# A change to a kernel

A Trainium2 kernel in Tile for eight cores. Each change is traced through the code before it is run; then its result is given, and at the end why.

## The inputs

From the reference program:

~~~python
D_MODEL = 1024
BATCH = 1
SEQ = 256
DEPTH = 2
GRID_W = 64
N_FOURIER_GROUPS = 4
FOURIER_GROUP_DIM = D_MODEL // 8
FOURIER_WIDTH = N_FOURIER_GROUPS * FOURIER_GROUP_DIM
CHUNK = 128
N_GATE_GROUPS = 4
GATE_GROUP_DIM = D_MODEL // 8
GATE_WIDTH = N_GATE_GROUPS * GATE_GROUP_DIM
AB_IN_WIDTH = FOURIER_WIDTH + 2 * GATE_WIDTH
AB_OUT_WIDTH = FOURIER_WIDTH + GATE_WIDTH
HEAD_DIM = 128
N_HEADS = D_MODEL // HEAD_DIM
N_KV_HEADS = 2
KV_GROUP = N_HEADS // N_KV_HEADS
QKV_WIDTH = (N_HEADS + 2 * N_KV_HEADS) * HEAD_DIM
Q_BLOCK = 128
ROPE_THETA = 10000.0
ROPE_FREQS_PER_AXIS = HEAD_DIM // 4
D_FF = ((8 * D_MODEL // 3 + 255) // 256) * 256
EPS = 1e-6
N_EVEN = (DEPTH + 1) // 2
N_ODD = DEPTH // 2
kernel_name = "hybrid_fourier_gmlp_axial_gqa_macaron_encoder"
_drawn_inputs = setup_float32
def setup_float32(seed: int = 0) -> dict:
    key = jax.random.key(0)
    ks = jax.random.split(key, 24)
    f32 = jnp.float32
    def w(k, shape, fan_in):
        return jax.random.normal(k, shape, f32) * (fan_in ** -0.5)
    def gain(k, shape):
        return 1.0 + 0.02 * jax.random.normal(k, shape, f32)
    return {
        "x": jax.random.normal(ks[0], (BATCH, SEQ, D_MODEL), f32),
        "ffn1_norm": gain(ks[1], (DEPTH, D_MODEL)),
        "ffn1_w_gate": w(ks[2], (DEPTH, D_MODEL, D_FF), D_MODEL),
        "ffn1_w_up": w(ks[3], (DEPTH, D_MODEL, D_FF), D_MODEL),
        "ffn1_w_down": w(ks[4], (DEPTH, D_FF, D_MODEL), D_FF),
        "mix_norm": gain(ks[5], (DEPTH, D_MODEL)),
        "ab_w_in": w(ks[6], (N_EVEN, D_MODEL, AB_IN_WIDTH), D_MODEL),
        "ab_v_norm": gain(ks[7], (N_EVEN, N_GATE_GROUPS, GATE_GROUP_DIM)),
        "ab_w_s": w(ks[8], (N_EVEN, N_GATE_GROUPS, CHUNK, CHUNK), CHUNK),
        "ab_b_s": gain(ks[9], (N_EVEN, N_GATE_GROUPS, CHUNK)),
        "ab_w_out": w(ks[10], (N_EVEN, AB_OUT_WIDTH, D_MODEL), AB_OUT_WIDTH),
        "attn_w_qkv": w(ks[11], (N_ODD, D_MODEL, QKV_WIDTH), D_MODEL),
        "attn_q_norm": gain(ks[12], (N_ODD, HEAD_DIM)),
        "attn_k_norm": gain(ks[13], (N_ODD, HEAD_DIM)),
        "attn_w_o": w(ks[14], (N_ODD, N_HEADS * HEAD_DIM, D_MODEL), N_HEADS * HEAD_DIM),
        "ffn2_norm": gain(ks[15], (DEPTH, D_MODEL)),
        "ffn2_w_gate": w(ks[16], (DEPTH, D_MODEL, D_FF), D_MODEL),
        "ffn2_w_up": w(ks[17], (DEPTH, D_MODEL, D_FF), D_MODEL),
        "ffn2_w_down": w(ks[18], (DEPTH, D_FF, D_MODEL), D_FF),
        "final_norm": gain(ks[19], (D_MODEL,)),
    }
def setup_float32(seed=0):
    import zlib
    import numpy as np
    out = dict(_drawn_inputs(seed))
    spreads = {}
    factors = {'ffn1_norm': 4.815,
     'mix_norm': 3.323,
     'ab_v_norm': 7.763,
     'ab_b_s': 7.877,
     'attn_q_norm': 29.54,
     'attn_k_norm': 25.717,
     'ffn2_norm': 6.114,
     'final_norm': 8.028}
    for name, (base, spread) in spreads.items():
        noise = np.random.default_rng([zlib.crc32(name.encode()), seed]).standard_normal(out[name].shape)
        drawn = base * np.exp(spread * noise) if base else spread * noise
        out[name] = __import__('jax').numpy.asarray(drawn.astype(out[name].dtype))
    for name, factor in factors.items():
        out[name] = (out[name] * factor).astype(out[name].dtype)
    return out
def setup_inputs():
    return {k: jnp.asarray(v).astype(jnp.bfloat16) for k, v in setup_float32(0).items()}
~~~

## The kernel

This version passes the check below. Lines that stand in the diff are not repeated here, as marked.

~~~python
import numpy as np
import ml_dtypes
import concourse.bass as bass
import concourse.tile as tile
from concourse import mybir
ALL = ("core_a", "core_b", "hbm")
BF = mybir.dt.bfloat16
F32 = mybir.dt.float32
I32 = mybir.dt.int32
HF = mybir.dt.float16
ACT = mybir.ActivationFunctionType
ALU = mybir.AluOpType
AX = mybir.AxisListType
ENG = mybir.EngineType
P = 128
D = 1024
KT = 8
HS = 352
NS = 2
T = 256 // NS
TO = T // 8
W = KT * TO
EPS = 1e-6
PS = 1.0 / 64
RS_K, RS_S, RS_A, RS_B, RS_C = 1587601152.0, -4.41, 3.7265551576353593, 5.507511431433243, 4.880844425134606
def input_shard_spec():
    spec = {}
    for f in ("ffn1", "ffn2"):
        spec[f + "_w_gate"] = (None, None, ALL)
        spec[f + "_w_up"] = (None, None, ALL)
        spec[f + "_w_down"] = (None, ALL, None)
    spec["attn_w_o"] = (None, ALL, None)
    return spec
def _tables():
    hf, bf = np.float16, ml_dtypes.bfloat16
    ident = np.eye(P)
    perm = np.zeros((P, P))
    for i in range(0, P, 2):
        perm[i + 1, i] = -1.0
        perm[i, i + 1] = 1.0
    d = np.arange(128)
    ang = 2 * np.pi * np.outer(d, d) / 128
    cd, sd = np.cos(ang) / np.sqrt(128), np.sin(ang) / np.sqrt(128)
    percore = np.zeros((8, P, 128))
    for r in range(8):
        h = r % 2
        percore[r] = np.concatenate([cd[:, h * 64:h * 64 + 64], sd[:, h * 64:h * 64 + 64]], 1)
    s = np.arange(256)
    angs = 2 * np.pi * np.outer(s, s) / 256
    cs, ss = np.cos(angs) / 16, -np.sin(angs) / 16
    sel = np.tile(np.eye(16), (8, 1))
    small = np.concatenate([perm, sel], 1)
    big = np.concatenate([cs[:128], cs[128:], ss[:128], ss[128:]], 1)
    epsr = np.zeros((P, P), np.float32)
    epsr[0] = np.float32(EPS)
    epsr[0] = epsr[0].astype(bf)
    epsr[1] = np.float32(EPS) - epsr[0]
    identb = np.concatenate([ident, epsr], 1)
    rows, cols = s // 64, s % 64
    inv = 10000.0 ** (-np.arange(32, dtype=np.float32) / 32)
    a = np.concatenate([rows[:, None] * inv[None], cols[:, None] * inv[None]], 1)
    rope = np.concatenate([np.repeat(np.cos(a), 2, 1).T, np.repeat(np.sin(a), 2, 1).T], 1)
    return small.astype(hf), big.astype(hf), percore.astype(hf), rope.astype(np.float32), identb.astype(bf)
def kernel(tc, ins, outs):
    nc = tc.nc
    small_np, big_np, percore_np, rope_np, ident_np = _tables()
    small_d = nc.inline_tensor(small_np, name="small_tab")
    big_d = nc.inline_tensor(big_np, name="big_tab")
    percore_d = nc.inline_tensor(percore_np, name="percore_tab")
    rope_d = nc.inline_tensor(rope_np, name="rope_tab")
    ident_d = nc.inline_tensor(ident_np, name="ident_tab")
    pid = nc.sync.partition_id()
    grp = pid // 2
    kv = pid // 4
    dma = nc.sync.dma_start
    adma = nc.scalar.dma_start
    with (
        tc.sbuf_pool(name="const", bufs=1) as cp,
        tc.sbuf_pool(name="wts", bufs=1) as wp,
        tc.sbuf_pool(name="act", bufs=2) as ap,
        tc.sbuf_pool(name="comm", bufs=1) as mp,
        tc.psum_pool(name="ps", bufs=1) as ps,
    ):
        rs_send = [[mp.tile([P, D], HF, name=f"rss{i}_{s}") for s in range(NS)] for i in range(2)] * 3
        rs_recv = [[mp.tile([P, D], HF, name=f"rsr{i}_{s}") for s in range(NS)] for i in range(6)]
        ag_send = [[mp.tile([P, W], HF, name=f"ags{i}_{s}") for s in range(NS)] for i in range(2)] * 3
# ... lines 87 to 133 stand in the diff
        wout = wp.tile([P, D], BF, name="wout")
        wsr = wp.tile([P, P], BF, name="wsr")
        wsT = wp.tile([P, P], HF, name="wsT")
# ... lines 137 to 162 stand in the diff
        wo = wp.tile([P, D], BF, name="wo")
# ... lines 164 to 178 stand in the diff
        nc.vector.memset(ones_h[:], 1.0 / 128)
# ... lines 180 to 210 stand in the diff
        h0 = cp.tile([P, KT, 256], HF, name="h0")
        rr0 = cp.tile([P, 256], F32, name="rr0")
        x = [cp.tile([P, W], F32, name=f"x{s}") for s in range(NS)]
        qkcol = cp.tile([P, 2], F32, name="qkcol")
        def gain(idx):
            return gcol[:, idx * 8:(idx + 1) * 8]
# ... lines 217 to 224 stand in the diff
        ):
            sems = list(cc.sems)
            def a2a(dst, src):
                sem = sems.pop()
                inc = cc.remote_dma_broadcast_einops(dst, src, remote_sem=sem, rearrange="R (S p) f -> S (R p) f")
                cc.wait_inc(sem, inc, acquire=[dst])
            def gather(dst, src, pat="R p f -> S p R f"):
                sem = sems.pop()
                inc = cc.remote_dma_broadcast_einops(dst, src, remote_sem=sem, repeat=pat)
                cc.wait_inc(sem, inc, acquire=[dst])
            def h_of(i, s, k):
                return h0[:, k, s * T:(s + 1) * T] if i is None else ag_recv[i][:, s, :, k, :]
            def r_of(i, s, n):
                r = rr0[:, s * T:(s + 1) * T] if i is None else nr_recv[i][:, s].rearrange("p r t -> p (r t)")
                return r.unsqueeze(1).to_broadcast([P, n, T])
            def proj(i, s, dst, w):
                vw = dst if i is None else dst.rearrange("p (r t) -> p r t", r=8)
                for k in range(KT):
# ... lines 243 to 248 stand in the diff
                t = bank(tag, [512])
                for _ in range(n):
                    mm(t[:], lhsT=warmw[:, 0:128], rhs=warmw[:], start=True, stop=True)
            def start_t(c):
                tp = bank(f"pd{c}", [KT, 128], BF)
                for k in range(KT):
# ... lines 255 to 262 stand in the diff
                junk = ap.tile([P, D], HF, name="junk", bufs=1)
                A.activation(junk[:], xt[c][:], ACT.Square, accum_out=ssq[:])
                st["ssq", c] = ssq
            def start_h(c, k, n):
                V.tensor_tensor(h0[:, k:k + n, c * 128:(c + 1) * 128], st["tp", c][:, k:k + n, :],
                                gain(0)[:, k:k + n].unsqueeze(2).to_broadcast([P, n, 128]), ALU.mult)
            def start_n(c):
                ms = ap.tile([P, 1], F32, name="ms0")
                V.tensor_scalar(ms[:], st["ssq", c][:], 1.0 / D, EPS, ALU.mult, ALU.add)
                rstd = ap.tile([P, 1], F32, name="rstd0")
                rsqrt(rstd[:], ms[:], 1)
                dg = ap.tile([P, P], F32, name="dg")
                V.tensor_scalar(dg[:], identf[:], rstd[:], None, ALU.mult)
                st["dg", c] = dg
            def start_r(c):
                rb = bank("pd2", [P])
                mm(rb[:], lhsT=ones_f[:], rhs=st["dg", c][:], start=True, stop=True)
                A.copy(rr0[:, c * 128:(c + 1) * 128], rb[:])
            def gate(s, hi, w, part):
                lo, n = (0, 2) if part == "A" else (2, 1)
                pg = bank("pg" + part, [n, T])
                for m in range(n):
                    c = MC[lo + m]
                    proj(hi, s, pg[:, m, :], lambda k: w[0][:, k, c:c + 128])
                st["pg", s, part] = pg
            def gate_act(s, hi):
                t = ap.tile([P, 3, T], F32, name="tg")
                sg = ap.tile([P, 3, T], F32, name="sg")
                s2 = ap.tile([P, 3, T], F32, name="s2")
                parts = (("A", 0, 2), ("B", 2, 1))
                for p, lo, n in parts:
                    V.tensor_tensor(t[:, lo:lo + n, :], st["pg", s, p][:], r_of(hi, s, n), ALU.mult)
                    A.activation(sg[:, lo:lo + n, :], t[:, lo:lo + n, :], ACT.Silu)
                for p, lo, n in parts:
                    V.tensor_tensor(s2[:, lo:lo + n, :], sg[:, lo:lo + n, :], r_of(hi, s, n), ALU.mult)
                st["s2", s] = s2
                st["a", s] = ap.tile([P, 3, T], HF, name="a")
            def up(s, hi, w, m):
                if m != 1:
                    st["pu", s, m] = bank("puA" if m == 0 else "puB", [2 - m // 2, T])
                pu = st["pu", s, 0][:, m, :] if m < 2 else st["pu", s, 2][:, 0, :]
                c = MC[m]
                proj(hi, s, pu, lambda k: w[1][:, k, c:c + 128])
            def up_act(s, m, n):
                V.scalar_tensor_tensor(st["a", s][:, m:m + n, :], st["pu", s, m][:], PS, st["s2", s][:, m:m + n, :], ALU.mult, ALU.mult)
            def send(i, s, terms, scale=None):
                out = rs_send[i][s]
                for b, (c, n) in enumerate(((0, 512), (512, 256), (768, 256))):
                    pd = bank(f"pd{b}", [n])
                    for z, (lhsT, w) in enumerate(terms):
                        mm(pd[:], lhsT=lhsT, rhs=w[:, c:c + n], start=z == 0, stop=z == len(terms) - 1)
                    o = out[:, c:c + n]
                    if b == 1:
                        if scale is None:
                            V.tensor_copy(o, pd[:])
                        else:
                            V.tensor_scalar(o, pd[:], scale, None, ALU.mult)
                    elif scale is None:
                        A.copy(o, pd[:])
# ... lines 322 to 327 stand in the diff
                for j in range(KT):
                    mm(pr_[s][:, j * TO:(j + 1) * TO], lhsT=rs_recv[i][s][:, j * 128:(j + 1) * 128], rhs=sel, start=True, stop=True)
                V.scalar_tensor_tensor(x[s][:], pr_[s], scale / PS, x[s][:], ALU.mult, ALU.add)
                sq = ap.tile([P, W], BF, name="sq")
# ... lines 332 to 352 stand in the diff
                def red(s):
# ... lines 354 to 364 stand in the diff
                    up_act(s, 0, 2)
# ... lines 366 to 380 stand in the diff
                mm(rc[:], lhsT=nr_recv[i][0:1, s].rearrange("p r t -> p (r t)"), rhs=ones_f[0:1, 0:1], start=True, stop=True)
                return rc
            def fourier(i, hi, gidx, prev):
                fx, fh, fr = prev
                zf = cp.tile([P, 256], HF, name="zf")
                uv = cp.tile([P, 2, 256], HF, name="uv")
                G = cp.tile([P, 256], HF, name="G")
                ysb, vns, pvg = [], [], []
                def part1(s, mid):
                    cols = slice(s * T, (s + 1) * T)
                    puv = bank("pgA", [2, T])
                    proj(hi, s, puv[:, 0, :], lambda k: wv[:, k, :])
# ... lines 393 to 404 stand in the diff
                    rcs = ap.tile([P, 1], F32, name="rcs")
                    V.tensor_copy(rcs[:], rc[:])
                    py = bank("pd1", [128])
                    mm(py[:], lhsT=zf[:, cols], rhs=dmat[:], start=True, stop=True)
                    vg = bank("puA", [128], HF)
                    tr(vg[:], uv[:, 0, cols], ident16[:])
                    vsq = ap.tile([P, 128], BF, name="vsq")
                    A.activation(vsq[:], uv[:, 0, cols], ACT.Square)
                    pm = bank("puB", [1])
                    mm(pm[:], lhsT=epsm, rhs=ones_b[:, 0:1], start=True, stop=False)
                    mm(pm[:], lhsT=vsq[:], rhs=ones_h[:, 0:1], start=False, stop=True)
                    y = ap.tile([P, 128], HF, name="y")
                    A.activation(y[:], py[:], ACT.Copy, scale=rcs[:])
                    ysb.append(y)
                    vr = ap.tile([P, 1], F32, name="vr")
                    rsqrt(vr[:], pm[:], 1)
                    vn = ap.tile([P, 128], HF, name="vn")
                    V.scalar_tensor_tensor(vn[:], vg[:], vr[:], vgain[:], ALU.mult, ALU.mult)
# ... lines 423 to 438 stand in the diff
                    mm(pf[0:64, :], lhsT=ysb[c][:, 64:128], rhs=big[:, 512 + c * 256:768 + c * 256], start=False, stop=c == 1)
                A.activation(G[0:64, :], pf[0:64, :], ACT.Copy, scale=PS)
                send(i, 0, [(G[:, 0:T], wout[:])])
                part3(1)
                send(i, 1, [(G[:, T:2 * T], wout[:])])
                both(i, gidx)
                table(ACT.Silu)
            def attention(i, hi, gidx, prev):
                fx, fh, fr = prev
                vT = cp.tile([P, 256], HF, name="vTa")
# ... lines 449 to 455 stand in the diff
                    proj(hi, s, pv[:], lambda k: wvv[:, k, :])
                    sq = ap.tile([P, 2, T], BF, name="sqq")
                    gq = ap.tile([P, 2, T], HF, name="gq")
# ... lines 459 to 470 stand in the diff
                    pp = bank("pd0", [2, T])
                    mm(pp[:].rearrange("p z t -> p (z t)"), lhsT=perm, rhs=gq[:].rearrange("p z t -> p (z t)"), start=True, stop=True)
                    cosb = rope[:, 0, cols].unsqueeze(1).to_broadcast([P, 2, T])
                    sinb = rope[:, 1, cols].unsqueeze(1).to_broadcast([P, 2, T])
# ... lines 475 to 480 stand in the diff
                    m2 = ap.tile([P, 2], F32, name="m2")
# ... lines 482 to 522 stand in the diff
                    e = ap.tile([P, 256], HF, name="e")
                    es = ap.tile([P, 1], F32, name="es")
                    A.activation(e[:], psc[c][:], ACT.Exp, bias=mx[:], scale=rq[:], accum_out=es[:])
                    e_.append(e)
                    es_.append(es)
                for c in range(2):
                    pt = bank(("puA", "puB")[c], [256], HF)
                    for z in range(2):
                        tr(pt[:, z * 128:(z + 1) * 128], e_[c][:, z * 128:(z + 1) * 128], ident16[:])
                    pts = ap.tile([P, 256], HF, name="pts")
                    if c == 0:
                        V.tensor_copy(pts[:], pt[:])
                    else:
                        A.copy(pts[:], pt[:])
                    ptss.append(pts)
                for c in range(2):
                    V.reciprocal(es_[c][:], es_[c][:])
                for c in range(2):
                    po = bank(("pgA", "pgB")[c], [128])
                    for z in range(2):
                        mm(po[:], lhsT=vsb[z][:], rhs=ptss[c][:, z * 128:(z + 1) * 128], start=z == 0, stop=z == 1)
                    V.tensor_scalar(oT[:, c * 128:(c + 1) * 128], po[:], PS, None, ALU.mult)
                    send(i, c, [(oT[:, c * T:(c + 1) * T], wo[:])], scale=es_[c][:])
                both(i, gidx)
# ... lines 547 to 552 stand in the diff
                for s in range(NS):
                    V.tensor_copy(v3(x[s][:]), xp[:, :, s * TO:(s + 1) * TO])
            def fourier_consts():
                wsp = bank("puA", [P], BF)
                tr(wsp[:], wsr[:], idb)
                V.tensor_copy(wsT[:], wsp[:])
            def attn_consts():
                qp = bank("puA", [2], BF)
# ... lines 561 to 580 stand in the diff
            prev = ffn(2, 1, f2l0, GI["ffn1"] + 1, (nop, nop, nop))
            prev = ffn(3, 2, f1l1, GI["mix"] + 1, prev)
            table(ACT.Exp)
# ... lines 584 to 600 stand in the diff
~~~

## The check

Each version is built for the chip and then run in the instruction-level simulator with its race detector on. The run must end, and the outputs must be finite and agree with the reference within bounds. A version can fail by a data race, a semaphore race, a deadlock, NaN or inf, wrong values, a read of memory that it has not written, or a refusal by the build. The simulator fills memory that was never written with NaN and refuses most reads of bytes that still belong to an earlier tile. Tile gives a tile its slot at its first write; tiles of one tag take their slots in the order in which the code first writes them, while other ready work may be reordered; a deadlock over slots is found when the kernel is built.

## Change 1, to the kernel above

~~~diff
--- before.py
+++ after.py
@@ -87,47 +87,58 @@
         ag_recv = [mp.tile([P, NS, 8, KT, TO], HF, name=f"agr{i}") for i in range(5)]
         nr_send = [[mp.tile([P, TO], F32, name=f"nrs{i}_{s}") for s in range(NS)] for i in range(2)] * 3
         nr_recv = [mp.tile([P, NS, 8, TO], F32, name=f"nrr{i}") for i in range(5)]
-        fin_send = [mp.tile([TO, D], BF, name=f"fs{s}") for s in range(NS)]
-        fin_recv = [mp.tile([8 * TO, D], BF, name=f"fr{s}") for s in range(NS)]
+        fin_send = [mp.tile([TO, D], HF, name=f"fs{s}") for s in range(NS)]
+        fin_recv = [mp.tile([8 * TO, D], HF, name=f"fr{s}") for s in range(NS)]
+        fr_send = [mp.tile([TO, 1], F32, name=f"frs{s}") for s in range(NS)]
+        fr_recv = [mp.tile([8 * TO, 1], F32, name=f"frr{s}") for s in range(NS)]
+        V = nc.vector
+        A = nc.scalar
+        warmw = cp.tile([P, 512], BF, name="warmw")
+        V.memset(warmw[:], 0.0)
+        scr = cp.tile([1, 1], F32, name="scr")
+        V.memset(scr[:], 0.0)
         xt = [cp.tile([P, D], BF, name=f"xt{c}") for c in range(2)]
         identb = cp.tile([P, 2 * P], BF, name="identb")
         idb = identb[:, 0:P]
         small = cp.tile([P, 144], HF, name="small")
         perm, sel = small[:, 0:128], small[:, 128:144]
         big = cp.tile([P, 1024], HF, name="big")
-        rowg = cp.tile([64, P], BF, name="rowg")
+        rowg = cp.tile([16, P], BF, name="rowg")
+        rowg2 = cp.tile([40, P], BF, name="rowg2")
         xo = cp.tile([NS * TO, D], BF, name="xo")
         dma(out=xt[0][:], in_=ins["x"][0, 0:128, :])
         adma(out=identb[:], in_=ident_d[:, :])
-        for i, n in enumerate(["ffn1_norm", "mix_norm", "ffn2_norm"]):
-            adma(out=rowg[i * 16:(i + 1) * 16, :], in_=ins[n].rearrange("l (j p) -> (l j) p", p=P))
-        adma(out=rowg[48:56, :], in_=ins["final_norm"].rearrange("(j p) -> j p", p=P))
-        def load_ffn(name, l, step, q, into=None, first=None):
-            if into:
-                g, u, d = into
-            else:
-                g = wp.tile([P, KT, HS], BF, name=f"{name}g{l}")
-                u = wp.tile([P, KT, HS], BF, name=f"{name}u{l}")
-                d = wp.tile([P, 3, D], BF, name=f"{name}d{l}")
-                nc.gpsimd.memset(d[0:32, 2, :], 0.0)
-            ds_ = ins[name + "_w_down"][l]
+        adma(out=rowg[:], in_=ins["ffn1_norm"].rearrange("l (j p) -> (l j) p", p=P))
+        def ffn_tiles(name, l):
+            g = wp.tile([P, KT, HS], BF, name=f"{name}g{l}")
+            u = wp.tile([P, KT, HS], BF, name=f"{name}u{l}")
+            d = wp.tile([P, 3, D], BF, name=f"{name}d{l}")
+            nc.gpsimd.memset(d[0:32, 2, :], 0.0)
+            return g, u, d
+        def ffn_pieces(tiles, name, l, hd):
+            g, u, d = tiles
+            out = []
             for t, n in ((g, "_w_gate"), (u, "_w_up")):
                 src = ins[name + n][l].rearrange("(k p) m -> p k m", p=P)
-                for k in range(0, KT, step):
-                    q(out=t[:, k:k + step, :], in_=src[:, k:k + step, :])
-                if first:
-                    first()
-                    first = None
+                for k in range(0, KT, 2):
+                    out.append((t[:, k:k + 2, :], src[:, k:k + 2, :], 0.55))
+            ds_ = ins[name + "_w_down"][l]
             for m in range(2):
-                for r in range(0, 128, 128 * step // 2):
-                    e = r + 128 * step // 2
-                    q(out=d[r:e, m, :], in_=ds_[m * 128 + r:m * 128 + e, :])
-            q(out=d[32:128, 2, :], in_=ds_[256:352, :])
-            return g, u, d
-        f1l0 = load_ffn("ffn1", 0, 2, dma, first=lambda: dma(out=xt[1][:], in_=ins["x"][0, 128:256, :]))
+                for r in range(0, 128, hd):
+                    out.append((d[r:r + hd, m, :], ds_[m * 128 + r:m * 128 + r + hd, :], 0.8 * hd / 128))
+            out.append((d[32:128, 2, :], ds_[256:352, :], 0.6))
+            return out
+        f1l0 = ffn_tiles("ffn1", 0)
+        for n, (o, i, _) in enumerate(ffn_pieces(f1l0, "ffn1", 0, 128)):
+            if n == 8:
+                dma(out=xt[1][:], in_=ins["x"][0, 128:256, :])
+            dma(out=o, in_=i)
         dma(out=small[:], in_=small_d[:, :])
         for s in range(NS):
             dma(out=xo[s * TO:(s + 1) * TO, :], in_=ins["x"][0, bass.ds(pid * TO + s * T, TO), :])
+        dma(out=rowg2[0:16, :], in_=ins["mix_norm"].rearrange("l (j p) -> (l j) p", p=P))
+        dma(out=rowg2[16:32, :], in_=ins["ffn2_norm"].rearrange("l (j p) -> (l j) p", p=P))
+        dma(out=rowg2[32:40, :], in_=ins["final_norm"].rearrange("(j p) -> j p", p=P))
         wf = wp.tile([P, KT, 128], BF, name="wf")
         wu = wp.tile([P, KT, 128], BF, name="wu")
         wv = wp.tile([P, KT, 128], BF, name="wv")
@@ -137,26 +148,21 @@
         dmat = wp.tile([P, 128], HF, name="dmat")
         brow = wp.tile([1, P], BF, name="brow")
         vgain = wp.tile([P, P], BF, name="vgain")
-        nc.gpsimd.memset(vgain[:, 0:64], 1.0)
         win = ins["ab_w_in"][0].rearrange("(k p) m -> p k m", p=P)
         nc.gpsimd.memset(wu[:, :, 0:64], 0.0)
-        for k in (0, 4):
-            dma(out=wf[:, k:k + 4, :], in_=win[:, k:k + 4, bass.ds(grp * 128, 128)])
+        nc.gpsimd.memset(vgain[:, 0:64], 1.0)
         for k in (0, 4):
             dma(out=wv[:, k:k + 4, 64:128], in_=win[:, k:k + 4, bass.ds(pid * 64 + 1024, 64)])
             dma(out=wv[:, k:k + 4, 0:64], in_=win[:, k:k + 4, bass.ds(grp * 128 + 1088 - (pid % 2) * 64, 64)])
+            dma(out=wu[:, k:k + 4, 64:128], in_=win[:, k:k + 4, bass.ds(pid * 64 + 512, 64)])
         for k in (0, 4):
-            dma(out=wu[:, k:k + 4, 64:128], in_=win[:, k:k + 4, bass.ds(pid * 64 + 512, 64)])
+            dma(out=wf[:, k:k + 4, :], in_=win[:, k:k + 4, bass.ds(grp * 128, 128)])
         dma(out=dmat[:], in_=percore_d[bass.ds(pid, 1), :, :].rearrange("o p q -> (o p) q"))
         dma(out=wsr[:], in_=ins["ab_w_s"][0, bass.ds(grp, 1), :, :].rearrange("o p q -> (o p) q"))
         dma(out=brow[:], in_=ins["ab_b_s"][0, bass.ds(grp, 1), :])
         dma(out=vgain[:, 64:128], in_=ins["ab_v_norm"][0].rearrange("g (h d) -> (g h) d", h=2)[bass.ds(pid, 1), :].to_broadcast([P, 64]))
-        for c in (0, 512):
-            dma(out=big[:, c:c + 512], in_=big_d[:, c:c + 512])
-        dma(out=wout[0:64, :], in_=ins["ab_w_out"][0, bass.ds(pid * 64, 64), :])
-        dma(out=wout[64:128, :], in_=ins["ab_w_out"][0, bass.ds(pid * 64 + 512, 64), :])
-        f2l0 = load_ffn("ffn2", 0, 1, dma)
-        f1l1 = load_ffn("ffn1", 1, 1, dma)
+        f2l0 = ffn_tiles("ffn2", 0)
+        f1l1 = ffn_tiles("ffn1", 1)
         wq = wp.tile([P, KT, 128], BF, name="wq")
         wk = wp.tile([P, KT, 128], BF, name="wk")
         wvv = wp.tile([P, KT, 128], BF, name="wvv")
@@ -164,15 +170,31 @@
         rope = wp.tile([P, 2, 256], F32, name="rope")
         qkrow = cp.tile([2, P], BF, name="qkrow")
         wqkv = ins["attn_w_qkv"][0].rearrange("(k p) m -> p k m", p=P)
+        queue = [
+            (big[:], big_d[:, :], 0.8),
+            (wout[0:64, :], ins["ab_w_out"][0, bass.ds(pid * 64, 64), :], 0.4),
+            (wout[64:128, :], ins["ab_w_out"][0, bass.ds(pid * 64 + 512, 64), :], 0.4),
+        ]
+        queue += ffn_pieces(f2l0, "ffn2", 0, 64)
+        queue += ffn_pieces(f1l1, "ffn1", 1, 64)
         for t, off in ((wk, kv * 128 + 1024), (wq, pid * 128), (wvv, kv * 128 + 1280)):
-            for k in range(0, KT, 2):
-                dma(out=t[:, k:k + 2, :], in_=wqkv[:, k:k + 2, bass.ds(off, 128)])
-        dma(out=qkrow[0:1, :], in_=ins["attn_k_norm"][:, :])
-        dma(out=qkrow[1:2, :], in_=ins["attn_q_norm"][:, :])
-        for z in range(2):
-            dma(out=rope[:, z, :], in_=rope_d[:, z * 256:(z + 1) * 256])
-        for r in (0, 64):
-            dma(out=wo[r:r + 64, :], in_=ins["attn_w_o"][0][r:r + 64, :])
+            for k in range(0, KT, 4):
+                queue.append((t[:, k:k + 4, :], wqkv[:, k:k + 4, bass.ds(off, 128)], 0.73))
+        queue.append((qkrow[0:1, :], ins["attn_k_norm"][:, :], 0.05))
+        queue.append((qkrow[1:2, :], ins["attn_q_norm"][:, :], 0.05))
+        queue.append((rope[:].rearrange("p a b -> p (a b)"), rope_d[:, :], 0.8))
+        queue += [(wo[r:r + 64, :], ins["attn_w_o"][0][r:r + 64, :], 0.4) for r in (0, 64)]
+        queue += ffn_pieces(f1l0, "ffn2", 1, 64)
+        f2l1 = f1l0
+        def release(us):
+            while queue and us > 0:
+                o, i, cost = queue.pop(0)
+                first = o[0:1]
+                while len(first.shape) > 2:
+                    first = first[:, 0]
+                nc.gpsimd.memset(first[:, 0:1], 0.0)
+                dma(out=o, in_=i)
+                us -= cost
         ones_d = cp.tile([P, P], BF, name="ones_d")
         nc.vector.memset(ones_d[:], 1.0 / D)
         ones_h = cp.tile([P, P], BF, name="ones_h")
@@ -180,31 +202,25 @@
         ones_b = cp.tile([P, P], BF, name="ones_b")
         nc.vector.memset(ones_b[:], 1.0)
         ones_f = cp.tile([P, P], F32, name="ones_f")
-        nc.gpsimd.memset(ones_f[:], 1.0)
+        nc.vector.memset(ones_f[:], 1.0)
         epsm = identb[:, P:2 * P]
-        scr = cp.tile([1, 1], F32, name="scr")
-        nc.vector.memset(scr[:], 0.0)
-        warmw = cp.tile([P, 512], BF, name="warmw")
-        nc.gpsimd.memset(warmw[:], 0.0)
         mm = nc.tensor.matmul
         tr = nc.tensor.transpose
-        V = nc.vector
-        A = nc.scalar
         prm = ps.tile([P, 512], F32, name="prm", tag="prm")
         pr_ = [prm[:, s * 144:s * 144 + W] for s in range(NS)]
         pm_ = [prm[:, s * 144 + W:s * 144 + W + TO] for s in range(NS)]
         def table(f):
             A.activation(scr[:], scr[:], f)
-        def rsqrt(out, m, n):
-            y = ap.tile([P, n], F32, name=f"nwy{n}")
-            e = ap.tile([P, n], F32, name=f"nwe{n}")
-            V.tensor_scalar(y[:].bitcast(I32), m.bitcast(I32), -0.5, RS_K, ALU.mult, ALU.add)
-            V.scalar_tensor_tensor(e[:], y[:], RS_S, m, ALU.mult, ALU.mult)
-            V.tensor_tensor(e[:], e[:], y[:], ALU.mult)
-            q = ap.tile([P, n], F32, name=f"nwq{n}")
-            V.scalar_tensor_tensor(q[:], e[:], RS_A, e[:], ALU.add, ALU.mult)
-            V.scalar_tensor_tensor(q[:], q[:], RS_B, e[:], ALU.add, ALU.mult)
-            V.scalar_tensor_tensor(out, q[:], RS_C, y[:], ALU.add, ALU.mult)
+        def rsqrt(out, m, n, p=P):
+            y = ap.tile([P, n], F32, name=f"nwy{n}")[0:p, :]
+            e = ap.tile([P, n], F32, name=f"nwe{n}")[0:p, :]
+            V.tensor_scalar(y.bitcast(I32), m.bitcast(I32), -0.5, RS_K, ALU.mult, ALU.add)
+            V.scalar_tensor_tensor(e, y, RS_S, m, ALU.mult, ALU.mult)
+            V.tensor_tensor(e, e, y, ALU.mult)
+            q = ap.tile([P, n], F32, name=f"nwq{n}")[0:p, :]
+            V.scalar_tensor_tensor(q, e, RS_A, e, ALU.add, ALU.mult)
+            V.scalar_tensor_tensor(q, q, RS_B, e, ALU.add, ALU.mult)
+            V.scalar_tensor_tensor(out, q, RS_C, y, ALU.add, ALU.mult)
         ident16 = cp.tile([P, P], HF, name="ident16")
         identf = cp.tile([P, P], F32, name="identf")
         gcol = cp.tile([P, 64], F32, name="gcol")
@@ -217,8 +233,8 @@
         GI = {"ffn1": 0, "mix": 2, "ffn2": 4, "final": 6}
         def v3(t):
             return t.rearrange("p (j t) -> p j t", j=KT)
-        nsem = NS * 17
-        shared = [t[:] for l in rs_recv for t in l] + [t[:] for t in ag_recv + nr_recv + fin_recv]
+        nsem = NS * 18
+        shared = [t[:] for l in rs_recv for t in l] + [t[:] for t in ag_recv + nr_recv + fin_recv + fr_recv]
         with (
             tc.collective(replica_groups=[list(range(8))], shared_outs=shared, sems=nsem) as cc,
             tc.manual_schedule(engines={ENG.PE, ENG.Activation, ENG.DVE, ENG.Pool}),
@@ -243,6 +259,7 @@
                     mm(vw, lhsT=w(k), rhs=h_of(i, s, k), start=k == 0, stop=k == KT - 1)
             st = {}
             MC = (0, 128, 224)
+            REL = [(1.1, 0.8, 1.1), (0, 0, 0.5), (1.1, 0.8, 1.1), (1.1, 0.8, 1.1), (0.5, 0.5, 0.5), (0, 0, 0)]
             def bank(tag, shape, dt=F32):
                 return ps.tile([P] + shape, dt, name="b_" + tag, tag=tag)
             def warm(tag, n):
@@ -255,8 +272,8 @@
                     tr(tp[:, k, :], xt[c][:, k * 128:(k + 1) * 128], idb)
                 if c == 0:
                     gp = bank("pd2", [64], BF)
-                    tr(gp[:, 0:56], rowg[0:56, :], identb[0:56, 0:56])
-                    V.tensor_copy(gcol[:, 0:56], gp[:, 0:56])
+                    tr(gp[:, 0:16], rowg[:], identb[0:16, 0:16])
+                    V.tensor_copy(gcol[:, 0:16], gp[:, 0:16])
                 st["tp", c] = tp
             def start_sq(c):
                 ssq = ap.tile([P, 1], F32, name="ssq")
@@ -322,6 +339,7 @@
                     else:
                         A.activation(o, pd[:], ACT.Copy, scale=scale)
                 a2a(rs_recv[i][s][:], out[:])
+                release(REL[i][0])
             def down(i, s, w):
                 send(i, s, [(st["a", s][:, m, :], w[2][:, m, :]) for m in range(3)])
             def reduce_x(i, s, scale):
@@ -332,21 +350,21 @@
                 A.activation(sq[:], x[s][:], ACT.Square)
                 st["sq", s] = sq
             def reduce_h(i, s, gidx):
-                xg = ag_send[i][s] if i < 5 else ap.tile([P, W], F32, name="xgf")
+                xg = ag_send[i][s] if i < 5 else ap.tile([P, W], HF, name="xgf")
                 V.tensor_tensor(v3(xg[:]), v3(x[s][:]), gain(gidx).unsqueeze(2).to_broadcast([P, KT, TO]), ALU.mult)
                 if i < 5:
                     gather(ag_recv[i][:, s].rearrange("p r k t -> p r (k t)"), xg[:])
+                    release(REL[i][1])
                 st["xg", s] = xg
             def reduce_r(i, s):
                 sq = st["sq", s]
                 mm(pm_[s], lhsT=epsm, rhs=ones_b[:, 0:TO], start=True, stop=False)
                 for j in range(KT):
                     mm(pm_[s], lhsT=ones_d[:], rhs=sq[:, j * TO:(j + 1) * TO], start=False, stop=j == KT - 1)
-                r = nr_send[i][s] if i < 5 else ap.tile([P, TO], F32, name="rfin")
+                r = nr_send[i][s]
                 rsqrt(r[:], pm_[s], TO)
-                if i < 5:
-                    gather(nr_recv[i][:, s], r[:])
-                st["r", s] = r
+                gather(nr_recv[i][:, s], r[:])
+                release(REL[i][2])
             def nop():
                 pass
             def ffn(i, hi, w, gidx, prev):
@@ -354,11 +372,18 @@
                     return lambda: reduce_x(i, s, 0.5), lambda: reduce_h(i, s, gidx), lambda: reduce_r(i, s)
                 for s in range(NS):
                     fx, fh, fr = prev if s == 0 else red(0)
+                    if hi is None and s == 1:
+                        start_r(1)
                     gate(s, hi, w, "A")
-                    if hi is None:
-                        start_r(s)
+                    if hi is None and s == 0:
+                        start_r(0)
+                        start_t(1)
                     gate(s, hi, w, "B")
                     gate_act(s, hi)
+                    if hi is None and s == 0:
+                        start_h(1, 0, 4)
+                        start_h(1, 4, 4)
+                        start_n(1)
                     up(s, hi, w, 0)
                     fx()
                     up(s, hi, w, 1)
@@ -366,15 +391,18 @@
                     fh()
                     up(s, hi, w, 2)
                     up_act(s, 2, 1)
-                    fr()
+                    if i < 5 or s == 0:
+                        fr()
                     down(i, s, w)
                     if hi is None and s == 0:
                         late_consts()
                 return red(1)
             def both(i, gidx):
                 for s in range(NS):
+                    warm("puA", 2)
                     reduce_x(i, s, 1.0)
                     reduce_h(i, s, gidx)
+                    warm("puA", 1)
                     reduce_r(i, s)
             def rcol(i, s, tag):
                 rc = bank(tag, [1])
@@ -393,12 +421,12 @@
                     proj(hi, s, puv[:, 1, :], lambda k: wu[:, k, :])
                     pz = bank("pgB", [T])
                     proj(hi, s, pz[:], lambda k: wf[:, k, :])
+                    t = ap.tile([P, 2, T], F32, name="tuv")
+                    V.tensor_tensor(t[:], puv[:], r_of(hi, s, 2), ALU.mult)
                     A.copy(zf[:, cols], pz[:])
+                    A.activation(uv[:, :, cols], t[:], ACT.Gelu_apprx_tanh)
                     mid[0]()
                     mid[1]()
-                    t = ap.tile([P, 2, T], F32, name="tuv")
-                    V.tensor_tensor(t[:], puv[:], r_of(hi, s, 2), ALU.mult)
-                    A.activation(uv[:, :, cols], t[:], ACT.Gelu_apprx_tanh)
                 def part2(s):
                     cols = slice(s * T, (s + 1) * T)
                     rc = rcol(hi, s, "puB")
@@ -423,16 +451,18 @@
                     vns.append(vn)
                 def part3(s):
                     cols = slice(s * T, (s + 1) * T)
-                    psx = bank("pd2", [128])
+                    psx = bank("pgA", [128])
                     mm(psx[:], lhsT=ones_b[0:1, :], rhs=brow[:], start=True, stop=False)
                     mm(psx[:], lhsT=vns[s][:], rhs=wsT[:], start=False, stop=True)
                     V.scalar_tensor_tensor(G[64:128, cols], psx[64:128, :], PS, uv[64:128, 1, cols], ALU.mult, ALU.mult)
                 part1(0, (fx, fh))
                 fr()
                 part2(0)
+                warm("pd0", 2)
                 part1(1, (nop, nop))
+                release(3.5)
+                part2(1)
                 part3(0)
-                part2(1)
                 pf = bank("pgB", [256])
                 for c in range(2):
                     mm(pf[0:64, :], lhsT=ysb[c][:, 0:64], rhs=big[:, c * 256:c * 256 + 256], start=c == 0, stop=False)
@@ -449,7 +479,8 @@
                 kT = cp.tile([P, 256], HF, name="kT")
                 qT = cp.tile([P, 256], HF, name="qT")
                 vsb, rqs, dgs, kr = [], [], [], []
-                def part1(s, mid):
+                def part1(s):
+                    cols = slice(s * T, (s + 1) * T)
                     pk, pq, pv = bank("pgA", [T]), bank("pgB", [T]), bank("puA", [T])
                     proj(hi, s, pk[:], lambda k: wk[:, k, :])
                     proj(hi, s, pq[:], lambda k: wq[:, k, :])
@@ -459,12 +490,11 @@
                     for z, p in enumerate((pk, pq)):
                         A.activation(sq[:, z, :], p[:], ACT.Square)
                         A.activation(gq[:, z, :], p[:], ACT.Copy, scale=qkcol[:, z:z + 1])
-                    mid[0]()
-                    mid[1]()
-                    st["att", s] = (pv, sq, gq)
+                    A.copy(vT[:, cols], pv[:])
+                    st["att", s] = (sq, gq)
                 def part2(s):
                     cols = slice(s * T, (s + 1) * T)
-                    pv, sq, gq = st["att", s]
+                    sq, gq = st["att", s]
                     ms = bank("puB", [2])
                     for z in range(2):
                         mm(ms[:, z:z + 1], lhsT=sq[:, z, :], rhs=ones_h[:, 0:1], start=True, stop=True)
@@ -475,6 +505,8 @@
                     t1 = ap.tile([P, 2, T], F32, name="t1")
                     nc.gpsimd.tensor_tensor(t1[:], gq[:], cosb, ALU.mult)
                     rc = rcol(hi, s, "pd2")
+                    rcs = ap.tile([P, 1], F32, name="rcs")
+                    V.tensor_copy(rcs[:], rc[:])
                     ee = ap.tile([P, 1], F32, name="ee")
                     V.reciprocal(ee[:], rc[:])
                     V.scalar_tensor_tensor(ee[:], ee[:], EPS, ee[:], ALU.mult, ALU.mult)
@@ -482,41 +514,45 @@
                     V.tensor_scalar(m2[:], ms[:], ee[:], None, ALU.add)
                     rkq = ap.tile([P, 2], F32, name="rkq")
                     rsqrt(rkq[:], m2[:], 2)
-                    rqs.append(rkq)
                     dg = ap.tile([P, P], F32, name="dgk")
                     V.tensor_scalar(dg[:], identf[:], rkq[:, 0:1], None, ALU.mult)
                     t2 = ap.tile([P, 2, T], F32, name="t2")
                     V.tensor_tensor(t2[:], pp[:], sinb, ALU.mult)
                     V.tensor_tensor(t1[:, 0, :], t1[:, 0, :], t2[:, 0, :], ALU.add)
-                    V.tensor_tensor(qT[:, cols], t1[:, 1, :], t2[:, 1, :], ALU.add)
+                    rq = ap.tile([P, 1], F32, name="rq")
+                    V.tensor_scalar(rq[:], rkq[:, 1:2], sc, None, ALU.mult)
+                    rqs.append(rq)
+                    st["rope", s] = (t1, t2, dg, rcs)
+                def part3(s):
+                    cols = slice(s * T, (s + 1) * T)
+                    t1, t2, dg, rcs = st["rope", s]
                     rb = bank("pd1", [P])
                     mm(rb[:], lhsT=ones_f[:], rhs=dg[:], start=True, stop=True)
                     V.tensor_tensor(kT[:, cols], t1[:, 0, :], rb[:], ALU.mult)
-                    V.tensor_tensor(vT[:, cols], pv[:], r_of(hi, s, 1).rearrange("p o t -> p (o t)"), ALU.mult)
-                def part3(s):
-                    cols = slice(s * T, (s + 1) * T)
+                    V.tensor_tensor(qT[:, cols], t1[:, 1, :], t2[:, 1, :], ALU.add)
                     pv = bank("pd2", [128], HF)
                     tr(pv[:], vT[:, cols], ident16[:])
                     v = ap.tile([P, 128], HF, name="v")
-                    A.copy(v[:], pv[:])
+                    A.activation(v[:], pv[:], ACT.Copy, scale=rcs[:])
                     vsb.append(v)
-                part1(0, (fx, fh))
+                sc = 128 ** -0.5
+                part1(0)
+                fx()
+                fh()
                 fr()
                 part2(0)
-                part1(1, (nop, nop))
+                part1(1)
+                part3(0)
                 part2(1)
-                sc = 128 ** -0.5
+                part3(1)
                 oT = cp.tile([P, 256], HF, name="oT")
                 psc, es_, e_, ptss = [], [], [], []
                 for c in range(2):
                     p = bank(("pgA", "pgB")[c], [256])
                     mm(p[:], lhsT=qT[:, c * 128:(c + 1) * 128], rhs=kT[:], start=True, stop=True)
                     psc.append(p)
-                for s in range(2):
-                    part3(s)
                 for c in range(2):
-                    rq = ap.tile([P, 1], F32, name="rq")
-                    V.tensor_scalar(rq[:], rqs[c][:, 1:2], sc, None, ALU.mult)
+                    rq = rqs[c]
                     mx = ap.tile([P, 1], F32, name="mx")
                     V.tensor_reduce(mx[:], psc[c][:], AX.X, ALU.max)
                     V.scalar_tensor_tensor(mx[:], mx[:], -1.0, rq[:], ALU.mult, ALU.mult)
@@ -547,6 +583,9 @@
                 table(ACT.Silu)
             def late_consts():
                 V.tensor_copy(ident16[:], idb)
+                gp = bank("pgB", [64], BF)
+                tr(gp[:, 0:40], rowg2[:], identb[0:40, 0:40])
+                V.tensor_copy(gcol[:, 16:56], gp[:, 0:40])
                 xp = bank("pd2", [KT, NS * TO], BF)
                 for k in range(KT):
                     tr(xp[:, k, :], xo[:, k * 128:(k + 1) * 128], identb[0:NS * TO, 0:NS * TO])
@@ -561,20 +600,17 @@
                 tr(qp[:], qkrow[:], identb[0:2, 0:2])
                 V.tensor_copy(qkcol[:], qp[:])
             table(ACT.Silu)
+            warm("puA", 6)
             start_sq(0)
             start_sq(1)
             V.tensor_copy(identf[:], idb)
             start_t(0)
-            start_t(1)
             start_h(0, 0, 4)
             start_h(0, 4, 4)
             start_n(0)
-            start_h(1, 0, 4)
-            start_h(1, 4, 4)
-            start_n(1)
-            warm("puA", 4)
+            warm("puA", 2)
+            release(1.6)
             prev = ffn(0, None, f1l0, GI["mix"], (nop, nop, nop))
-            f2l1 = load_ffn("ffn2", 1, 1, dma, into=f1l0)
             table(ACT.Gelu_apprx_tanh)
             fourier_consts()
             fourier(1, 0, GI["ffn2"], prev)
@@ -584,17 +620,26 @@
             attn_consts()
             attention(4, 3, GI["ffn2"] + 1, prev)
             fx, fh, fr = ffn(5, 4, f2l1, GI["final"], (nop, nop, nop))
+            yo = [cp.tile([P, D], BF, name=f"yo{s}") for s in range(NS)]
             for s in range(NS):
                 if s == 1:
                     fx()
                     fh()
-                    fr()
-                y = ap.tile([P, W], BF, name="yfin")
-                V.tensor_tensor(v3(y[:]), v3(st["xg", s][:]), st["r", s][:].unsqueeze(1).to_broadcast([P, KT, TO]), ALU.mult)
-                py = bank(("pgA", "pgB")[s], [D], BF)
+                sq, xg = st["sq", s], st["xg", s]
+                py = bank(("pgA", "pgB")[s], [D], HF)
                 for j in range(KT):
-                    tr(py[0:TO, j * 128:(j + 1) * 128], y[:, j * TO:(j + 1) * TO], idb)
+                    tr(py[0:TO, j * 128:(j + 1) * 128], xg[:, j * TO:(j + 1) * TO], ident16[:])
+                pm = bank("puA", [1])
+                mm(pm[0:TO, :], lhsT=epsm[:, 0:TO], rhs=ones_b[:, 0:1], start=True, stop=False)
+                for j in range(KT):
+                    mm(pm[0:TO, :], lhsT=sq[:, j * TO:(j + 1) * TO], rhs=ones_d[:, 0:1], start=False, stop=j == KT - 1)
                 V.tensor_copy(fin_send[s][:, 0:512], py[0:TO, 0:512])
                 A.copy(fin_send[s][:, 512:1024], py[0:TO, 512:1024])
                 gather(fin_recv[s][:], fin_send[s][:], "R p f -> S (R p) f")
-                dma(out=outs[0][0, s * T:(s + 1) * T, :], in_=fin_recv[s][:])
+                rsqrt(fr_send[s][:], pm[0:TO, :], 1, TO)
+                gather(fr_recv[s][:], fr_send[s][:], "R p f -> S (R p) f")
+                rows = outs[0][0, s * T:(s + 1) * T, :]
+                V.tensor_scalar(yo[s][:, 0:512], fin_recv[s][:, 0:512], fr_recv[s][:], None, ALU.mult)
+                dma(out=rows[:, 0:512], in_=yo[s][:, 0:512])
+                A.activation(yo[s][:, 512:1024], fin_recv[s][:, 512:1024], ACT.Copy, scale=fr_recv[s][:])
+                adma(out=rows[:, 512:1024], in_=yo[s][:, 512:1024])
~~~

### Trace

**Step 1. The diff in order.**
- Constants: `fin_send`/`fin_recv` become HF; `fr_send`/`fr_recv` are new; `warmw` and `scr` are memset on DVE early; `rowg` splits into `rowg[16]` and `rowg2[40]`.
- Loading: `ffn_tiles`, `ffn_pieces`, `queue` and `release` replace `load_ffn`. Each release does a Pool memset of one element, then a sync DMA. The `ffn2` layer 1 weights reuse the `f1l0` tiles.
- `rsqrt` gains `p`. `nsem` goes from 34 to 36. The table `REL` is added.
- `start_t(1)`, `start_h(1)`, `start_n(1)` and `start_r` move into `ffn(0)`. `gcol` is filled in two parts.
- `reduce_h`, `reduce_r` and the `fr()` guard change for i=5. Warm matmuls are added on `puA` and `pd0`.
- `fourier`: `tuv` moves before `mid`, `part2(1)` goes before `part3(0)`, and `psx` moves from `pd2` to `pgA`.
- `attention`: `vT` is stored unscaled, `rcs` scales `v`, and the parts are reordered.
- Tail: PSUM tags `pgA`/`pgB` in HF, `pm` in `puA`, two gathers per slice, and `yo`.

**Step 2. Is every queued weight written before its first read in program order?**
The costs are: big 0.8, wout 2×0.4; f2l0 8×0.55, 4×0.4, 0.6; f1l1 the same; qkv 6×0.73; qkrow 2×0.05; rope 0.8; wo 2×0.4; f2l1 the same 13 pieces.
- `release(1.6)`: big and both wout pieces.
- ffn(0): down s0 takes f2l0 pieces 1-2, fh 3-4, fr 5-6, down s1 7-8.
- fourier: fh (0.8) takes 9-10, fr (1.1) takes 11-13. f2l0 is complete before ffn(2).
- `release(3.5)`: f1l1 pieces 1-7. `both`: 0.5 takes piece 8, then 0.5 takes 9-10.
- ffn(2): down s0 takes 11-13, so f1l1 is complete before ffn(3). Then fh takes wk, fr takes wq, down s1 takes wvv.
- ffn(3): fh takes qkrow, qkrow, rope. fr takes wo, wo and f2l1 piece 1. Down s0 takes 2-3, fh 4-5, fr 6-7, down s1 8-10.
- attention: fh takes 11-12, fr takes 13.

`attn_consts` reads `qkrow` after ffn(3), and ffn(5) reads f2l1 after attention. Every read follows its write.

**Step 3. Does a reload overwrite `f1l0` while it is still needed?**
The first f2l1 piece goes out in ffn(3), and the last read of `f1l0` is `down(0, 1, w)`. The write is traced after every reader, so the tracked write-after-read edge covers it. No overwrite.

**Step 4. Are the release memsets legal?**
`first` reduces to `[1, 1]`: `t[:, k:k+2, :]` gives partition 0, `d[64:128]` partition 64, `d[32:128, 2]` partition 32, `wout[64:128]` partition 64. The rearranged rope is 2-D. The one odd case is `(qkrow[1:2, :], ...)`, a Pool memset starting at partition 1. Does the build demand quadrant starts? The Trainium skill gives GpSimd core k the partitions 16k to 16k+15, and states element alignment for start addresses. It does not say that a one-partition Pool write may not start at partition 1. This stays a real but unproved risk of refusal.

**Step 5. Can Pool memset and sync DMA race or lock?**
Both write the first element of the same destination, so the DMA waits for the memset. The memset waits only on earlier accesses, all traced before it. Pool is scheduled in program order and nothing before a memset needs the DMA behind it. No cycle.

**Step 6. Startup.**
`start_t(0)` uses `pd0` and `pd2` (gp, copied at once). `gate(0,"A")` reads `h0` columns 0-127, written by `start_h(0)`. `start_r(0)` writes `rr0[:, 0:128]` before `gate_act(0)` reads it. `start_t(1)` takes `pd1`; `start_h(1)` reads it before `send` needs `pd1`. `start_r(1)` takes `pd2` after `late_consts` has copied `xp` out, and its `dg` was made in trip s=0. `h0` columns 128-255 are written before gate s=1.

**Step 7. Gain columns.**
`tr(gp[:, 0:16], rowg[:], ...)` fills `gcol` 0-15, both ffn1 layers. `rowg2` rows 0-15 are mix, 16-31 ffn2, 32-39 final, which land at columns 16-55. Indices GI 2, 4, 6 times 8 give 16, 32, 48. The first use of `gain(2)` is fh in s=1, after `late_consts`. The `pgB` tile there follows `gate_act(0)`'s read. It holds.

**Step 8. Fourier banks.**
`pgA`: puv(0), puv(1), psx(0), psx(1). puv(1) is read by the `tuv` multiply before psx(0) is written, and psx(0) by the G product before psx(1). `pgB`: pz(1) is copied to `zf` before `pf`. `tuv` for s=1 reads `nr_recv[0][:, 1]`, gathered by `fr()` before `part1(1)`. `y`, `vn` and `rcs` each have two tiles for two slots. Warm on `pd0` follows the last send's read, and warm on `puA` follows `vg` or `pts` reads.

**Step 9. Attention.**
`part1(1)` reads slice 1 of `ag_recv[3]`, gathered by `fh()` before it. `pv` in `puA` is drained in part1. `pd2` holds rc, then the transposed v. rc is read by `V.tensor_copy(rcs...)` and the reciprocal before the next write. Is the scale placed right? After the transpose, partitions are tokens and `rcs` is the per-token r, so `scale=rcs[:]` equals the old column multiply. Raw v in fp16 carries the residual's magnitude times a gain near 3.3, far under 65504. `t1`, `t2`, `dgk`, `rq` use two slots for two slices. `sc` is assigned before the first call to `part2`.

**Step 10. Semaphores.**
a2a 6×2=12; h gathers 5×2=10; r gathers 5×2=10; fin 2; fr 2. The total is 36 = 2×18. `fr_recv` is in `shared`.

**Step 11. Tail.**
In ffn(5), trip s=0 calls `fr` of i=4, while s=1 skips `reduce_r(5,0)`, whose work is now `pm`. `sq` [128,16] as lhsT against `ones_d[:, 0:1]` gives [16,1], the mean, and the eps rows add 1e-6. `py` is 1024×2 = 2048 B, one bank, with HF in, HF identity and HF out. `st["sq", 0]` is read before `fx` makes slice 1's tile. `fr_recv` is [128,1] F32, which matches the 128 rows of `fin_recv`; it is a pointer scalar from partition 0 on both engines. Since x·gain is rounded to fp16 and scaled after the gather, the result carries a small fp16 rounding besides the bf16 rounding of the old `y`. `yo` adds 4096 B per partition; large tiles sum to roughly 150 KB, and with the smaller ones the total is about 197,000 B, under about 208 KiB.

**Step 12. `rsqrt` with p=16.**
Slices `[0:p, :]` are written before they are read. Each DVE op has one PSUM input (`m`) at most. The bitcast of `pm[0:TO, :]` is a 4-byte read. Legal.

**Step 13. Weighing.**
No ordering, value or slot fault survives. The riskiest new access is the one-element Pool memset at partition 1 of `qkrow`, which could only be a build refusal. For data, the riskiest is the early `f1l0` reload, closed by the release count that first reaches it in ffn(3). The forecast is a pass, with a refusal as the next possibility.

Verdict before the run: it passes the check (chance of passing: 74 in 100).

### Result

The version was refused by the build.

~~~text
AssertionError: Memset output 0 (qkrow_226) accesses 1 partitions starting at partition 1; an SBUF/PSUM operand of a non-DMA instruction must start at partition 0 (up to 128 partitions), 64 (up to 64) or 32 or 96 (up to 32)
~~~

## Trying a fix

Step 4 named this fault as its one possible refusal: `release` cuts `qkrow[1:2, :]` to one partition at partition 1, outside the starts 0, 32, 64 and 96. One legal two-row memset from partition 0, ahead of both row DMAs, keeps both of them gated.

~~~diff
--- before.py
+++ after.py
@@ -181,6 +181,6 @@
             for k in range(0, KT, 4):
                 queue.append((t[:, k:k + 4, :], wqkv[:, k:k + 4, bass.ds(off, 128)], 0.73))
-        queue.append((qkrow[0:1, :], ins["attn_k_norm"][:, :], 0.05))
-        queue.append((qkrow[1:2, :], ins["attn_q_norm"][:, :], 0.05))
+        queue.append((qkrow[0:1, :], ins["attn_k_norm"][:, :], 0.1, qkrow[:]))
+        queue.append((qkrow[1:2, :], ins["attn_q_norm"][:, :], 0))
         queue.append((rope[:].rearrange("p a b -> p (a b)"), rope_d[:, :], 0.8))
         queue += [(wo[r:r + 64, :], ins["attn_w_o"][0][r:r + 64, :], 0.4) for r in (0, 64)]
@@ -189,9 +189,10 @@
         def release(us):
             while queue and us > 0:
-                o, i, cost = queue.pop(0)
-                first = o[0:1]
+                o, i, cost, *g = queue.pop(0)
+                first = g[0] if g else o[0:1]
                 while len(first.shape) > 2:
                     first = first[:, 0]
-                nc.gpsimd.memset(first[:, 0:1], 0.0)
+                if cost > 0:
+                    nc.gpsimd.memset(first[:, 0:1], 0.0)
                 dma(out=o, in_=i)
                 us -= cost
~~~

The memset for `qkrow` now covers partitions 0 and 1 from start 0, and both DMAs overwrite it afterwards. The other queued slices start at 0, 32 or 64. The pair still costs 0.1, so the release positions stay as traced. What remains is a fault hidden behind the refusal, most plausibly in the new one-column F32 gather of `fr_send` or in the reordered banks. A pass is more likely than not. Chance of passing: 76 in 100.

The patched version passed the check.

The pass confirms that the start partition was the fault that the check met; the patched version was not run on a chip. The patch cures it: one legal memset now precedes both row DMAs, so the pacing stays and no part of the change is given up. The `qkrow` row 1 entry has no memset of its own, so it is paced only by the shared one. Skipping the memset for that row, with the old one-element memset kept for row 0, would also meet the rule of the message, but that version was not run.

## Why change 1 failed

The deciding rule is the build's own: a compute operand in SBUF or PSUM has to start on one of four partitions. The plain DMA into this row is exempt, and before the change the second norm row was written by DMA alone, with no compute write in front of it. Deriving the memset's address from the DMA's destination carried the row's start into an instruction that the rule binds.

On a chip. The build refuses this version, so no program exists and nothing reaches a chip.

The trace in hindsight. Step 4 went wrong. It singled out the right operand, "a Pool memset starting at partition 1", and asked whether the build demands quadrant starts. It then left that as a "real but unproved risk", because it had found no such prohibition for a Pool write. Not having found a rule was allowed to carry the step, and step 13 again ranked it only as a possible refusal.

The printed code held a hint: apart from this one, every queued destination starts at 0, 32 or 64, and the DMAs that start elsewhere, such as the second row block of `xo[s * TO:(s + 1) * TO, :]` or `rowg2[16:32, :]`, have no compute write in front of them.

The piece counts in step 2 recount correctly, up to `qkrow, qkrow, rope` in one release of 0.8, so the offending memset is certainly emitted. The 36 semaphores in step 10 recount too. Two side remarks are false, without bearing on the result. Step 11 says that trip s=0 of `ffn(5, ...)` calls `fr` of i=4, but that call is given `(nop, nop, nop)`, and `reduce_r(4, s)` has already run in `both`. Step 1 says that `start_r` moves into `ffn(0)`, but it was already called in `ffn` and only changes place there. Step 13's "No ordering, value or slot fault survives" says nothing against a refusal.

To carry over. When a compute instruction such as a pacing memset is placed in front of existing DMAs and takes its address from their destinations, list each destination's start partition: the message exempts a DMA from its start rule, but allows a compute operand only 0, 32, 64 or 96, with at most 32 partitions from 32 or 96 and 64 from 64.
